# A change to a kernel

A Trainium2 kernel in Tile. Each change is traced through the code before it is run; then its result is given, and at the end why.

## The inputs

From the reference program:

~~~python
D_MODEL = 1024
BATCH = 1
SEQ = 1024
DEPTH = 1
GRID_W = 64
HEAD_DIM = 64
N_HEADS_DIL = 8
N_HEADS_NA = 8
WIDTH_DIL = N_HEADS_DIL * HEAD_DIM
WIDTH_NA = N_HEADS_NA * HEAD_DIM
DIL_PATTERNS = ((128, 1), (512, 4), (2048, 16))
QUERY_BLOCK = 64
NA_ROWS_MAX = 8
NA_COLS = 16
T5_BUCKETS = 32
T5_MAX_DISTANCE = 1024
D_FF = 2816
CONV_WIDTH = 3
RMS_EPS = 1e-6
IN_SPLITS = (WIDTH_DIL, WIDTH_DIL, WIDTH_DIL, WIDTH_NA, WIDTH_NA, WIDTH_NA, D_MODEL, D_MODEL)
IN_COLS = sum(IN_SPLITS)
kernel_name = "hybrid_dilated_neighbourhood_gated_encoder"
_drawn_inputs = setup_inputs
def setup_inputs(seed: int = 0) -> dict:
    key = jax.random.key(seed)
    ks = jax.random.split(key, 20)
    f32 = jnp.float32
    nrm = lambda k, shape, s: (jax.random.normal(k, shape, f32) * s)
    return {
        "x": nrm(ks[0], (BATCH, SEQ, D_MODEL), 1.0),
        "c": nrm(ks[1], (BATCH, D_MODEL), 1.0),
        "w_ada": nrm(ks[2], (DEPTH, D_MODEL, 6 * D_MODEL), D_MODEL ** -0.5),
        "b_ada": nrm(ks[3], (DEPTH, 6 * D_MODEL), 0.02),
        "g_mix": 1.0 + nrm(ks[4], (DEPTH, D_MODEL), 0.02),
        "w_in": nrm(ks[5], (DEPTH, D_MODEL, IN_COLS), D_MODEL ** -0.5),
        "rel_bias": nrm(ks[6], (T5_BUCKETS, N_HEADS_DIL), 0.5),
        "na_rpb": nrm(ks[7], (DEPTH, N_HEADS_NA, 2 * NA_ROWS_MAX - 1, 2 * NA_COLS - 1), 0.5),
        "w_branch_dil": nrm(ks[8], (DEPTH, WIDTH_DIL, D_MODEL), WIDTH_DIL ** -0.5),
        "w_branch_na": nrm(ks[9], (DEPTH, WIDTH_NA, D_MODEL), WIDTH_NA ** -0.5),
        "w_out": nrm(ks[10], (DEPTH, D_MODEL, D_MODEL), D_MODEL ** -0.5),
        "g_ffn": 1.0 + nrm(ks[11], (DEPTH, D_MODEL), 0.02),
        "w_up": nrm(ks[12], (DEPTH, D_MODEL, 2 * D_FF), D_MODEL ** -0.5),
        "conv_w": nrm(ks[13], (DEPTH, CONV_WIDTH, 2 * D_FF), CONV_WIDTH ** -0.5),
        "conv_b": nrm(ks[14], (DEPTH, 2 * D_FF), 0.01),
        "w_down": nrm(ks[15], (DEPTH, D_FF, D_MODEL), D_FF ** -0.5),
        "g_final": 1.0 + nrm(ks[16], (D_MODEL,), 0.02),
    }
def setup_inputs(seed=0):
    import zlib
    import numpy as np
    out = dict(_drawn_inputs(seed))
    spreads = {}
    factors = {'g_mix': 8.0, 'g_ffn': 4.053, 'conv_b': 21.502, 'g_final': 8.289}
    for name, (base, spread) in spreads.items():
        noise = np.random.default_rng([zlib.crc32(name.encode()), seed]).standard_normal(out[name].shape)
        drawn = base * np.exp(spread * noise) if base else spread * noise
        out[name] = __import__('jax').numpy.asarray(drawn.astype(out[name].dtype))
    for name, factor in factors.items():
        out[name] = (out[name] * factor).astype(out[name].dtype)
    return out
~~~

## The kernel

This version passes the check below. Parts that the changes do not touch are left out, as marked.

~~~python
import contextlib
import math
import numpy as np
import concourse.bass as bass
from concourse import mybir
FT = mybir.dt.float32
FR = mybir.dt.float32r
AF = mybir.ActivationFunctionType
OP = mybir.AluOpType
PSUM = bass.MemoryType.PSUM
DRAM = bass.MemoryType.DRAM
S = 1024
D = 1024
KT = 8
FF = 22
EPS = 1e-6
NEG = -1e30
BIG = 3.0e38
G = 3
NA_T0 = (0, 2, 6, 10)
NA_NC = (6, 8, 8, 6)
def hybrid_encoder(tc, xT, c, w_ada, small, w_in, p1_bias, p23_bias, na_bias, ln2_mult, ident, w_br, w_out,
                   w_up, w_down, out):
    nc = tc.nc
    act, dve, pool, pe, sp = nc.scalar, nc.vector, nc.gpsimd, nc.tensor, nc.sync
    const = tc.alloc_tile_pool(name="const", bufs=1)
    wpool = tc.alloc_tile_pool(name="w", bufs=2)
    dram = tc.alloc_tile_pool(name="scr", bufs=1, space=DRAM)
    def f(ap):
        return ap.bitcast(FT)
    idt = const.tile([128, 128], FT, name="idt")
    sp.dma_start(idt, ident)
    sm = const.tile([128, 248], FT, name="sm")
    cs = const.tile([128, KT], FT, name="cs")
    sp.dma_start(cs, c)
    ones = const.tile([128, 1], FT, name="ones")
    dve.memset(ones, 1.0)
    ada = const.tile([128, 48], FT, name="ada")
    am1 = const.tile([128, KT], FT, name="am1")
    am2 = const.tile([128, KT], FT, name="am2")
    b_ada, g_mix, g_ffn, g_fin = sm[:, 0:48], sm[:, 48:56], sm[:, 56:64], sm[:, 64:72]
    conv = sm[:, 72:248].rearrange("p (j m) -> p j m", j=4)
    def split(raw, hi, lo, lo_eng):
        act.activation(hi, raw, AF.Copy)
        lo_eng.tensor_tensor(lo, raw, f(hi), OP.subtract)
    def w_load(src):
        raw = wpool.tile([128, KT, 128], FT, name="wraw")
        sp.dma_start(raw, src)
        return raw
    def w_split(raw, lo_eng):
        hi = wpool.tile([128, KT, 128], FR, name="whi")
        lo = wpool.tile([128, KT, 128], FR, name="wlo")
        split(raw, hi, lo, lo_eng)
        return hi, lo
    def weights(src, lo_eng):
        return w_split(w_load(src), lo_eng)
    def product(psum, w, moving, k0=0, n=KT, ks=None):
        whi, wlo = w
        for k in ks or range(n):
            mhi, mlo = moving(k)
            pe.matmul(psum, whi[:, k0 + k], mhi, start=k == 0, stop=False)
            pe.matmul(psum, whi[:, k0 + k], mlo, start=False, stop=False)
            pe.matmul(psum, wlo[:, k0 + k], mhi, start=False, stop=k == n - 1)
    halves = [slice(0, 512), slice(512, 1024)]
    hpool = tc.alloc_tile_pool(name="h", bufs=1, side="right")
    h = {}
    ps_g = tc.alloc_tile_pool(name="psg", bufs=2, space=PSUM)
    qkpool = tc.alloc_tile_pool(name="qk", bufs=3)
    def add_sums(pcol, sq, first):
        for t in range(4):
            pe.matmul(pcol[:, t:t + 1], sq[:, t * 128:(t + 1) * 128], ones, start=first and t == 0, stop=not first and t == 3,
                      skip_group_check=True)
    def rstd_of(pcol, n):
        r = wpool.tile([128, KT], FT, name="rs", bufs=2)
        dve.tensor_scalar(r[:, :n], pcol[:, :n], 1.0 / D, EPS, OP.mult, OP.add)
        act.activation(r[:, :n], r[:, :n], AF.Sqrt)
        dve.reciprocal(r[:, :n], r[:, :n])
        return r
    def bcast(r, psum_pool, tag, n=4):
        pb = psum_pool.tile([128, 512], FT, name="pbc", tag=tag)
        for t in range(n):
            pe.transpose(pb[:, t * 128:(t + 1) * 128], r[:, t:t + 1].to_broadcast([128, 128]), idt)
        return pb
    def h_tile(dtype=FR):
        return hpool.tile([128, 512], dtype, name="h", bufs=32)
    def ada_load(j):
        wt = []
        for t in range(KT):
            wt.append(work.tile([128, 512], FT, name="wada", bufs=14))
            sp.dma_start(wt[t], w_ada[j][:, t])
        return wt
    def ada_sums(parts):
        pa = ps_s.tile([128, 4], FT, name="pada", bufs=1)
        for i, (w, col) in enumerate(parts):
            for m in range(4):
                pe.matmul(pa[:, m:m + 1], w[:, m * 128:(m + 1) * 128], col, start=i + m == 0,
                          stop=i == len(parts) - 1 and m == 3, skip_group_check=True)
        return pa
    def ada_bias(j, pa):
        dve.tensor_tensor(ada[:, 4 * j:4 * j + 4], pa, b_ada[:, 4 * j:4 * j + 4], OP.add)
    def ada_rows(wt, ts, acc=None):
        for t in ts:
            if acc is None:
                acc = wt[t]
                dve.tensor_scalar(acc, acc, cs[:, t:t + 1], None, OP.mult)
            else:
                dve.scalar_tensor_tensor(acc, wt[t], cs[:, t:t + 1], acc, OP.mult, OP.add)
    def ada_rows_pool(wt, ts=range(3), acc=None):
        for t in ts:
            act.activation(wt[t], wt[t], AF.Copy, scale=cs[:, t:t + 1])
            if acc is None:
                acc = t
            else:
                pool.tensor_tensor(wt[acc], wt[acc], wt[t], OP.add)
    def ada_join(wt, a=3, b=0):
        dve.tensor_tensor(wt[a], wt[a], wt[b], OP.add)
    def ada_chunk(j, wt):
        ada_rows(wt, range(KT))
        ada_bias(j, ada_sums([(wt[0], ones)]))
    def x_load(hf):
        x = []
        for k in range(KT):
            x.append(work.tile([128, 512], FT, name="xl", bufs=1) if hf + k == KT else h_tile(FT))
            sp.dma_start(x[k], xT[k][:, halves[hf]])
        return x
    def squares(x, eng):
        accs = [work.tile([128, 512], FT, name="sq", bufs=2) for _ in range(2)]
        for k in range(KT):
            acc = accs[k // 4]
            sq = work.tile([128, 512], FT, name="mt", bufs=4) if k % 4 else acc
            act.activation(sq, x[k], AF.Square)
            if k % 4:
                eng[k // 4].tensor_tensor(acc, acc, sq, OP.add)
        pcol = ps_s.tile([128, KT], FT, name="pcol")
        add_sums(pcol, accs[0], True)
        add_sums(pcol, accs[1], False)
        return pcol
    def norm_bcast(pcol):
        return bcast(rstd_of(pcol, 4), ps_s, "pbc")
    def to_sbuf(pb):
        bc = work.tile([128, 512], FT, name="mt", bufs=4)
        act.activation(bc, pb, AF.Copy)
        return bc
    def scale_x(x, pb, bc, ks, e):
        for k in ks:
            e.tensor_tensor(x[k], x[k], pb if e is dve else bc, OP.mult)
    def modulate(x, hf, ks, lo_eng):
        for k in ks:
            a, b = am1[:, k:k + 1], ada[:, k:k + 1]
            hi, lo = h[hf, k] = h_tile(), h_tile()
            act.activation(hi, x[k], AF.Identity, bias=b, scale=a)
            t = work.tile([128, 512], FT, name="mt", bufs=4)
            dve.tensor_scalar(t, x[k], a, b, OP.mult, OP.add)
            lo_eng[k % 2].tensor_tensor(lo, t, f(hi), OP.subtract)
    def v_load(br, hv):
        return [w_load(w_in[(8, 20)[br] + 2 * hv + t]) for t in range(2)]
    def v_split(raws, lo_eng):
        hi = work.tile([128, KT, 256], FR, name="vwh")
        lo = work.tile([128, KT, 256], FR, name="vwl")
        for t in range(2):
            cc = slice(t * 128, t * 128 + 128)
            split(raws[t], hi[:, :, cc], lo[:, :, cc], lo_eng)
        return hi, lo
    va_s = dram.tile([S, 512], FT, name="vas")
    va_b = dram.tile([9, 128, 512], FT, name="vab")
    vb_c = dram.tile([S, 512], FT, name="vbc")
    vb_s = [dram.tile([64 * n, 512], FT, name=f"vb{cb}") for cb, n in enumerate(NA_NC)]
    g_scr = dram.tile([16, 128, S], FT, name="gs")
    o_scr = [dram.tile([4, 128, S], FT, name=n) for n in ("oa", "ob")]
    def v_product(st, w, p=None, ks=range(KT)):
        hi, lo = w
        p = ps_s.tile([128, 256], FT, name="pv", bufs=3) if p is None else p
        sc = slice(st % 4 * 128, st % 4 * 128 + 128)
        for k in ks:
            hhi, hlo = (t[:, sc] for t in h[st // 4, k])
            pe.matmul(p, hhi, hi[:, k], start=k == 0, stop=False)
            pe.matmul(p, hhi, lo[:, k], start=False, stop=False)
            pe.matmul(p, hlo, hi[:, k], start=False, stop=k == KT - 1)
        return p
    def v_out(br, hv, st, p):
        vs = work.tile([128, 256], FT, name="vs", bufs=3)
        act.activation(vs, p, AF.Copy)
        sp.dma_start((va_s, vb_c)[br][st * 128:st * 128 + 128, hv * 256:hv * 256 + 256], vs)
    work = tc.alloc_tile_pool(name="start", bufs=2, reuse_waits="tile")
    ps_s = tc.alloc_tile_pool(name="psst", bufs=1, space=PSUM, reuse_waits="tile")
    sig = work.tile([128, KT], FT, name="sig", bufs=1)
    act.activation(sig, cs, AF.Sigmoid)
    dve.tensor_tensor(cs, cs, sig, OP.mult)
    def am1_part(j):
        ks = slice(4 * j, 4 * j + 4)
        dve.scalar_tensor_tensor(am1[:, ks], ada[:, 8 + 4 * j:12 + 4 * j], 1.0, g_mix[:, ks], OP.add, OP.mult)
    with tc.manual_schedule(engines={e.engine for e in (sp, act, dve, pool, pe)}):
        x = [x_load(0)]
        sp.dma_start(sm, small)
        ada_w = {j: ada_load(j) for j in (2, 0)}
        qk_raw = [w_load(w_in[0]), w_load(w_in[4])]
        ada_w.update({j: ada_load(j) for j in (3, 1)})
        pcol = squares(x[0], (dve, dve))
        ada_rows(ada_w[2], range(2))
        pb = norm_bcast(pcol)
        ada_rows_pool(ada_w[2], range(2, 4))
        bc = to_sbuf(pb)
        ada_rows_pool(ada_w[2], (4,), 2)
        scale_x(x[0], pb, bc, range(4, 6), pool)
        ada_rows(ada_w[2], range(5, 7), ada_w[2][0])
        ada_join(ada_w[2], 0, 2)
        pa = ada_sums([(ada_w[2][7], cs[:, 7:8]), (ada_w[2][0], ones)])
        ada_rows_pool(ada_w[0])
        scale_x(x[0], pb, bc, range(6, 7), pool)
        scale_x(x[0], pb, bc, range(2), dve)
        ada_rows(ada_w[0], range(3, 6))
        ada_bias(2, pa)
        am1_part(0)
        ada_rows(ada_w[0], (6,), ada_w[0][3])
        ada_join(ada_w[0])
        ada_rows(ada_w[0], (7,), ada_w[0][3])
        pa = ada_sums([(ada_w[0][3], ones)])
        scale_x(x[0], pb, bc, range(2, 4), dve)
        qk_w = [w_split(raw, e) for raw, e in zip(qk_raw, (dve, pool))]
        ada_bias(0, pa)
        modulate(x[0], 0, range(4), (dve, dve))
        qk_psum = [ps_g.tile([128, 512], FT, name="pj") for _ in range(2)]
        for k in range(4):
            for p, w in zip(qk_psum, qk_w):
                product(p, w, lambda k: h[0, k], ks=[k])
        ada_rows_pool(ada_w[3])
        ada_rows(ada_w[3], range(3, 7))
        ada_join(ada_w[3])
        pa = ada_sums([(ada_w[3][7], cs[:, 7:8]), (ada_w[3][3], ones)])
        ada_rows_pool(ada_w[1])
        scale_x(x[0], pb, bc, range(7, 8), pool)
        ada_rows(ada_w[1], range(3, 7))
        v_raw = v_load(0, 0)
        x.append(x_load(1))
        v_w = v_split(v_raw, pool)
        ada_bias(3, pa)
        ada_join(ada_w[1])
        ada_rows(ada_w[1], (7,), ada_w[1][3])
        am1_part(1)
        pa = ada_sums([(ada_w[1][3], ones)])
        ada_bias(1, pa)
        modulate(x[0], 0, range(4, 8), (dve, dve))
        for k in range(4, 8):
            for p, w in zip(qk_psum, qk_w):
                product(p, w, lambda k: h[0, k], ks=[k])
        pvs = [v_product(0, v_w)]
        pcol = squares(x[1], (dve, pool))
        pvs.append(v_product(1, v_w, ks=range(4)))
        pb = norm_bcast(pcol)
        v_out(0, 0, 0, pvs[0])
        v_product(1, v_w, pvs[1], range(4, 8))
        bc = to_sbuf(pb)
        scale_x(x[1], pb, bc, range(0, 8, 2), dve)
        scale_x(x[1], pb, bc, range(1, 8, 2), pool)
        v_out(0, 0, 1, pvs[1])
        pvs += [v_product(st, v_w) for st in (2, 3)]
        modulate(x[1], 1, range(4), (dve, pool))
        for st in (2, 3):
            v_out(0, 0, st, pvs[st])
        modulate(x[1], 1, range(4, 8), (dve, pool))
        v_w = [v_w, v_split(v_load(0, 1), pool)]
        for j in (4, 5):
            ada_chunk(j, ada_load(j))
    def qk_tiles(br, pr, ws=None, ps=None):
        qt, kt = ((0, 4), (12, 16))[br]
        qs = [qkpool.tile([128, S], FR, name="qs") for _ in range(2)]
        ks = [qkpool.tile([128, S], FR, name="ks") for _ in range(2)]
        kl = qkpool.tile([128, S], FR, name="kl", bufs=2)
        qb = []
        def q_half(hf, w, p=None):
            cols = halves[hf]
            if p is None:
                p = ps_g.tile([128, 512], FT, name="pj")
                product(p, w, lambda k: h[hf, k])
            for i in range(2):
                a, b = slice(64 * i, 64 * i + 64), slice(64 - 64 * i, 128 - 64 * i)
                if br == 0:
                    parts = [(qs[i][:, cols], p)]
                else:
                    qv = qs[i].rearrange("p (c w r t) -> p r w c t", c=4, w=16, r=4)
                    pv = p.rearrange("p (r w c t) -> p r w c t", r=2, w=16, c=4)
                    parts = [(qv[:, cols.start // 256 + r], pv[:, r]) for r in range(2)]
                for d, pp in parts:
                    act.activation(d[a], pp[a], AF.Copy)
                    dve.tensor_tensor(d[b], pp[a], f(d[a]), OP.subtract)
        def q_blocks():
            for i in range(2):
                q = qkpool.tile([128, S], FR, name="qb", bufs=2)
                for r in range(4):
                    pool.tensor_scalar(q.rearrange("p (b r j) -> p r b j", b=8, r=4)[:, r],
                                       f(qs[i][:, 256 * r:256 * r + 256]).rearrange("p (b j) -> p b j", b=8), 1.0, None,
                                       OP.mult)
                qb.append(q)
        def k_half(hf, w, p=None):
            cols = halves[hf]
            if p is None:
                p = ps_g.tile([128, 512], FT, name="pj")
                product(p, w, lambda k: h[hf, k])
            for i in range(2):
                a, b = slice(64 * i, 64 * i + 64), slice(64 - 64 * i, 128 - 64 * i)
                act.activation(ks[i][a, cols], p[a], AF.Copy, scale=0.125)
                act.activation(ks[i][b, cols], p[a], AF.Copy, scale=0.125)
                dve.scalar_tensor_tensor(kl[a, cols], p[a], 0.125, f(ks[i][a, cols]), OP.mult, OP.subtract)
        if ws:
            for hf in range(2):
                q_half(hf, ws[0], None if hf else ps[0])
                k_half(hf, ws[1], None if hf else ps[1])
            q_blocks()
        else:
            w = weights(w_in[qt + pr], pool)
            for hf in range(2):
                q_half(hf, w)
            if br == 0:
                q_blocks()
            w = weights(w_in[kt + pr], pool)
            for hf in range(2):
                k_half(hf, w)
        return qs, ks, kl, qb
    def va_load(head, work):
        cc = slice(64 * head, 64 * head + 64)
        vr = work.tile([128, 17, 64], FT, name="vr", bufs=1)
        sp.dma_start(vr[:, 0:8], va_s.rearrange("(t p) n -> p t n", p=128)[:, :, cc])
        sp.dma_start(vr[:, 8:15], va_b[1:8].rearrange("j p n -> p j n")[:, :, cc])
        for x_, j in ((15, 0), (16, 8)):
            sp.dma_start(vr[0:64, x_], va_b[j, 0:64, cc])
        return vr
    def va_chunks(cc):
        v4 = va_s.rearrange("(r t) n -> r t n", r=4)[:, :, cc]
        for r in range(4):
            sp.dma_start(va_b[1:8, 32 * r:32 * r + 32, cc], v4[r, 16:240].rearrange("(j p) n -> j p n", p=32))
        for j, t0 in ((0, 0), (8, 240)):
            sp.dma_start(va_b[j, 0:64, cc].rearrange("(r p) n -> r p n", r=4), v4[:, t0:t0 + 16])
    def vb_load(head, work):
        cc = slice(64 * head, 64 * head + 64)
        vr = work.tile([128, 17, 64], FT, name="vr", bufs=1)
        for cb in range(4):
            n = NA_NC[cb]
            sp.dma_start(vr[:16 * n, 4 * cb:4 * cb + 4], vb_s[cb].rearrange("(g p) n -> p g n", g=4)[:, :, cc])
        return vr
    def vb_chunks(cc):
        for cb in range(4):
            t0, n = NA_T0[cb], NA_NC[cb]
            for r in range(4):
                sp.dma_start(vb_s[cb].rearrange("(w r t) n -> r w t n", r=4, t=n)[r, :, :, cc],
                             vb_c[256 * r:256 * r + 256, cc].rearrange("(w t) n -> w t n", t=16)[:, t0:t0 + n])
    qk = qk_tiles(0, 0, qk_w, qk_psum)
    for br in range(2):
        for hv in range(2):
            w = v_split(v_load(br, hv), pool) if br else v_w[hv]
            for st in range(8):
                if br + hv or st > 3:
                    v_out(br, hv, st, v_product(st, w))
            (va_chunks, vb_chunks)[br](slice(hv * 256, hv * 256 + 256))
            for j in range(2):
                jj = 4 + 4 * br + 2 * hv + j
                if jj > 5:
                    ada_chunk(jj, ada_load(jj))
    dve.scalar_tensor_tensor(am2, ada[:, 32:40], 1.0, g_ffn, OP.add, OP.mult)
    work.release()
    ps_s.release()
    ps_a = tc.alloc_tile_pool(name="psa", bufs=2, space=PSUM, reuse_waits="tile")
    def finish_o(po, dst):
        act.activation(dst, po[64:128], AF.Copy)
        dve.tensor_tensor(dst, po[0:64], dst, OP.add)
    def block_chunks(b):
        lo, hi = 32 * b - 16, 32 * b + 16
        if b == 0:
            return ((16, 48), (0, 16)), 192, 192
        if b == 7:
            return ((240, 256), (208, 240)), 0, 192
        return ((lo, hi), (hi, hi + 32)), 64, 256
    def attend_dil(pr, qk, work):
        qs, ks, kl, qb = qk
        u = [work.tile([128, S], FT, name=n) for n in ("u1", "u23")]
        st = work.tile([128, 2, 4, 8], FT, name="st")
        for i in range(2):
            head = 2 * pr + i
            a = slice(64 * i, 64 * i + 64)
            k4 = ks[i].rearrange("p (r t) -> p r t", r=4)
            l4 = kl.rearrange("p (r t) -> p r t", r=4)
            bt = work.tile([128, 768], FT, name="bias", bufs=2)
            sp.dma_start(bt[:, 0:384], p1_bias[head])
            sp.dma_start(bt[:, 384:768], p23_bias[head])
            pool.tensor_tensor(bt[:, 384:768], bt[:, 384:768], lnm, OP.add)
            vr = va_load(head, work)
            vv = work.tile([128, 17, 128], FR, name="vv")
            for m, cs_ in ((128, slice(0, 15)), (64, slice(15, 17))):
                act.activation(vv[:m, cs_, 0:64], vr[:m, cs_], AF.Copy)
                pool.tensor_tensor(vv[:m, cs_, 64:128], vr[:m, cs_], f(vv[:m, cs_, 0:64]), OP.subtract)
            def softmax(d, bias, pp, mi, li):
                dve.tensor_tensor_reduce(pp, d, bias, -1.0, BIG, OP.add, OP.min, mi)
                act.activation(pp, pp, AF.Exp, bias=mi, scale=-1.0, accum_out=li)
            def split_t(pt, m=128, c0=0, c1=512, tt=None):
                th, tl = tt or (work.tile([128, 512], FR, name="th", bufs=3), work.tile([128, 512], FR, name="tl", bufs=3))
                act.activation(th[:m, c0:c1], pt[:m, c0:c1], AF.Copy)
                dve.tensor_tensor(tl[:m, c0:c1], pt[:m, c0:c1], f(th[:m, c0:c1]), OP.subtract)
                return th, tl
            for r in range(4):
                s = ps_a.tile([128, 512], FT, name="S")
                P = work.tile([128, 2, 256], FT, name="P", bufs=5)
                for g in range(2):
                    d = s[:, 256 * g:256 * g + 256]
                    qc = slice(256 * r + 128 * g, 256 * r + 128 * g + 128)
                    kc = slice(256 * r, 256 * r + 256)
                    pe.matmul(d, qs[i][:, qc], ks[i][:, kc], start=True, stop=False)
                    pe.matmul(d, qs[i][a, qc], kl[a, kc], start=False, stop=True)
                    e = 2 * r + g
                    softmax(d, bt[:, 512 - 128 * g:768 - 128 * g], P[:, g], st[:, i, 2, e:e + 1], st[:, i, 3, e:e + 1])
                pt = ps_a.tile([128, 512], FT, name="T")
                for kc in range(2):
                    for g in range(2):
                        pe.transpose(pt[:, 256 * kc + 128 * g:256 * kc + 128 * g + 128],
                                     P[:, g, 128 * kc:128 * kc + 128], idt)
                tt = split_t(pt)
                if r % 2 == 0:
                    po = ps_a.tile([128, 512], FT, name="O")
                for kc in range(2):
                    for x_, t in enumerate(tt):
                        pe.matmul(po[:, 256 * (r % 2):256 * (r % 2) + 256], vv[:, 2 * r + kc],
                                  t[:, 256 * kc:256 * kc + 256], start=kc == 0 and x_ == 0, stop=kc == 1 and x_ == 1)
                if r % 2:
                    dst = u[1][a, 256 * r - 256:256 * r + 256]
                    finish_o(po, dst)
            at = {}
            po = [None, None]
            for n, bs in enumerate(((0, 7), (1, 2), (3, 4), (5, 6))):
                s = ps_a.tile([128, 512], FT, name="S")
                P = work.tile([128, 2, 256], FT, name="P", bufs=5)
                for x_, b in enumerate(bs):
                    chunks, off, w = block_chunks(b)
                    d = s[:, 256 * x_:256 * x_ + w]
                    qc = slice(128 * b, 128 * b + 128)
                    if w == 256:
                        (t0, _), (_, t1) = chunks
                        keys = [(d, slice(t0, t1), 32)]
                    else:
                        keys = [(d[:, c:c + 4 * (t1 - t0)], slice(t0, t1), t1 - t0)
                                for c, (t0, t1) in zip((0, 4 * (chunks[0][1] - chunks[0][0])), chunks)]
                    for dd, ts, t in keys:
                        pe.matmul(dd, qb[i][:, qc], k4[:, :, ts].rearrange("p r (c t) -> p c r t", t=t), start=True,
                                  stop=False)
                        pe.matmul(dd, qb[i][a, qc], l4[a, :, ts].rearrange("p r (c t) -> p c r t", t=t), start=False,
                                  stop=True)
                    softmax(d, bt[:, off:off + w], P[:, x_, :w], st[:, i, 0, b:b + 1], st[:, i, 1, b:b + 1])
                    at[b] = P[:, x_]
                if n == 0:
                    continue
                grp = ((0, 8, 1), (2, 3), (4, 5), (6, 7))[n - 1] if n < 3 else (4, 5, 6, 7)
                for js in ([grp] if n < 3 else [(4, 5), (6, 7)]):
                    pt = ps_a.tile([128, 512], FT, name="T")
                    c0, where = 0, {}
                    for j in js:
                        where[j] = c0
                        for b in (j - 1, j):
                            if 0 <= b < 8:
                                m = 64 if j in (0, 8) else 128
                                o = {(0, 0): 128, (0, 1): 0, (7, 7): 64, (7, 8): 0}.get((b, j), 128 * (j - b))
                                pe.transpose(pt[:m, c0:c0 + 128], at[b][:, o:o + m], idt)
# ... lines 459 to 464 left out
                    for j in js:
# ... lines 466 to 468 left out
                        for part in parts:
                            z = part[0] // 4
                            fresh = po[z] is None
                            if fresh:
                                po[z] = ps_a.tile([128, 512], FT, name="O")
# ... lines 474 to 482 left out
        xs = work.tile([128, 2, 2, 8], FT, name="xs")
        for r in range(4):
            for q in range(4):
                dve.tensor_copy(xs[32 * r:32 * r + 32, :, :, q:8:4], st[32 * q:32 * q + 32, :, 2:4, 2 * r:2 * r + 2])
        fa = work.tile([128, 2, 2, 8], FT, name="fa")
        fb = work.tile([128, 2, 2, 8], FT, name="fb")
        fl = work.tile([128, 2, 8], FT, name="fl")
        dve.tensor_tensor(fl, st[:, :, 0], xs[:, :, 0], OP.min)
        dve.tensor_tensor(fa[:, 0], fl, st[:, :, 0], OP.subtract)
        dve.tensor_tensor(fa[:, 1], fl, xs[:, :, 0], OP.subtract)
        act.activation(fa, fa, AF.Exp)
        dve.tensor_tensor(fb[:, 0], fa[:, 0], st[:, :, 1], OP.mult)
        dve.tensor_tensor(fb[:, 1], fa[:, 1], xs[:, :, 1], OP.mult)
        dve.tensor_tensor(fl, fb[:, 0], fb[:, 1], OP.add)
# ... lines 497 to 499 left out
        fx = work.tile([128, 2, 8], FT, name="fx")
# ... lines 501 to 503 left out
        for g, fac in ((0, fa[:, 0]), (1, fx)):
            for z in range(2):
                fw = work.tile([128, 4, 2, 64], FT, name="P", bufs=5)
                act.activation(fw, fac[:, :, 4 * z:4 * z + 4].rearrange("p i b -> p b i")
                               .rearrange("p b (i o) -> p b i o", o=1).to_broadcast([128, 4, 2, 64]), AF.Copy)
                pt = ps_a.tile([128, 512], FT, name="T")
# ... lines 510 to 518 left out
    def attend_na(pr, qk, work):
        qs, ks, kl, qb = qk
        oT = work.tile([128, S], FT, name="u1")
        for i in range(2):
            head = 2 * pr + i
            a = slice(64 * i, 64 * i + 64)
            kv, lv = (t.rearrange("p (r w t) -> p w r t", r=4, w=16) for t in (ks[i], kl))
            st = work.tile([128, 2, 8], FT, name="stb")
            vr = vb_load(head, work)
            vv = work.tile([128, 17, 128], FR, name="vv")
# ... lines 529 to 533 left out
            for cb in range(4):
                t0, n = NA_T0[cb], NA_NC[cb]
                kn = 48 * n
                bt = work.tile([128, 768], FT, name="bias", bufs=2)
                sp.dma_start(bt[:, :2 * kn], na_bias[head][:, col:col + 2 * kn])
                P = work.tile([128, 2, 384], FT, name="P", bufs=5)
                for R in range(2):
                    s = ps_a.tile([128, 512], FT, name="S")
# ... lines 542 to 548 left out
                    dve.tensor_tensor_reduce(pp, d, bt[:, kn * R:kn * R + kn], -1.0, BIG, OP.add, OP.min,
                                             st[:, 0, e:e + 1])
                    act.activation(pp, pp, AF.Exp, bias=st[:, 0, e:e + 1], scale=-1.0, accum_out=st[:, 1, e:e + 1])
                col += 2 * kn
                dve.reciprocal(st[:, 1, 2 * cb:2 * cb + 2], st[:, 1, 2 * cb:2 * cb + 2])
                for R in range(2):
                    pp = P[:, R, :kn]
                    (pool, dve)[R].tensor_scalar(pp, pp, st[:, 1, 2 * cb + R:2 * cb + R + 1], None, OP.mult)
                pn[cb] = P
            for pair in ((0, 3), (1, 2)):
                m = 16 * NA_NC[pair[0]]
                t3 = []
                spots = [[(cb, 0, 0), (cb, 1, 0), (cb, 1, 1), (cb, 3, 1)] for cb in pair]
                spots.append([(pair[0], 2, 0), (pair[0], 2, 1), (pair[1], 2, 0), (pair[1], 2, 1)])
                for sp4 in spots:
                    pt = ps_a.tile([128, 512], FT, name="T")
                    for x_, (cb, g, R) in enumerate(sp4):
                        pe.transpose(pt[:m, 128 * x_:128 * x_ + 128], pn[cb][:, R, m * (g - R):m * (g - R) + m], idt)
                    th = work.tile([128, 512], FR, name="th", bufs=3)
                    tl = work.tile([128, 512], FR, name="tl", bufs=3)
                    act.activation(th[:m], pt[:m], AF.Copy)
                    dve.tensor_tensor(tl[:m], pt[:m], f(th[:m]), OP.subtract)
                    t3.append((th, tl))
                po = ps_a.tile([128, 512], FT, name="O")
                for y, cb in enumerate(pair):
# ... lines 574 to 586 left out
    def gate_tile(t, work):
        w = weights(w_in[24 + t], pool)
        for hf, cols in enumerate(halves):
            p = ps_g.tile([128, 512], FT, name="pj")
            product(p, w, lambda k: h[hf, k])
            g = work.tile([128, 512], FT, name="gs")
            act.activation(g, p, AF.Copy)
            sp.dma_start(g_scr[t][:, cols], g)
    with tc.tile_pool(name="at", bufs=2, reuse_waits="tile") as work:
        lnm = work.tile([128, 384], FT, name="lnm", bufs=1)
# ... lines 597 to 607 left out
    ps = tc.alloc_tile_pool(name="ps", bufs=1, space=PSUM, reuse_waits="tile")
    mxpool = tc.alloc_tile_pool(name="mx", bufs=1, side="right", reuse_waits="tile")
    def half_tile(dtype=FT):
        return mxpool.tile([128, 512], dtype, name="x2", bufs=16)
    def load_x(src, hf, m):
        x = half_tile()
        sp.dma_start(x, src[m][:, halves[hf]])
        return x
    x2 = [[load_x(xT, hf, m) for m in range(KT)] for hf in range(2)]
    mpool = tc.alloc_tile_pool(name="mg", bufs=1, side="right", reuse_waits="tile")
    ms = [mpool.tile([128, KT, S], FR, name=n) for n in ("mhi", "mlo")]
    def o_operands(br, tp):
        o = [tp.tile([128, 4, S], FR, name=f"o{br}{n}") for n in ("hi", "lo")]
        for hf in range(2):
            for pr in range(4):
                raw = opool.tile([128, 512], FT, name="oraw", bufs=4)
                sp.dma_start(raw, o_scr[br][pr][:, halves[hf]])
                split(raw, o[0][:, pr, halves[hf]], o[1][:, pr, halves[hf]], dve)
        return o
    opool = tc.alloc_tile_pool(name="o", bufs=1, reuse_waits="tile")
    o = [o_operands(0, opool)]
    with tc.tile_pool(name="gate", bufs=1, reuse_waits="tile") as work:
        o.append(o_operands(1, work))
        for m in range(KT):
            w = weights(w_br[m], pool)
            for hf in range(2):
                sg = []
                for br in range(2):
                    g = work.tile([128, 512], FT, name="g", bufs=4)
                    sp.dma_start(g, g_scr[8 * br + m][:, halves[hf]])
                    act.activation(g, g, AF.Sigmoid)
                    p = ps.tile([128, 512], FT, name="pj", bufs=6)
                    product(p, w, lambda k: [t[:, k, halves[hf]] for t in o[br]], 4 * br, 4)
                    dve.tensor_tensor(g, p, g, OP.mult)
                    sg.append(g)
                dve.tensor_tensor(sg[0], sg[0], sg[1], OP.add)
                split(sg[0], ms[0][:, m, halves[hf]], ms[1][:, m, halves[hf]], dve)
    opool.release()
    def operand(t, hi, lo, lo_eng):
        act.activation(hi, t, AF.Copy)
        lo_eng.tensor_tensor(lo, t, f(hi), OP.subtract)
    STEPS = (("11", "B11"), ("S2", "T2"), ("S1", "T1"), ("S3", "T3"), ("12", "B21"), ("S4", "B22"), ("22", "T4"))
    names = tuple(b for _, b in STEPS)
    def a_operands(raw, n, work, st):
# ... lines 652 to 654 left out
        def pair(src, names, hi, lo):
            split(src, hi, lo, pool)
            for i, name in enumerate(names):
                st[name] = (hi[:, i], lo[:, i])
        pool.tensor_tensor(S1, a21, a22, OP.add)
        pool.tensor_tensor(S2, S1, a11, OP.subtract)
        pool.tensor_tensor(a21, a11, a21, OP.subtract)
        hi, lo = (wpool.tile([128, KT, 128], FR, name=t).rearrange("p (a b) m -> p a b m", a=2)[:, :, :n]
# ... lines 663 to 665 left out
        hi, lo = (work.tile([128, 2, n, 128], FR, name=t, bufs=3) for t in ("wsh", "wsl"))
# ... lines 667 to 669 left out
        hi, lo = (work.tile([128, 2, n, 128], FR, name=t, bufs=3) for t in ("wsh", "wsl"))
# ... lines 671 to 675 left out
    def products(st, n, moving, done, seq=range(7)):
        p, c = {}, {}
        def bank(x_):
            p[x_] = ps.tile([128, 512], FT, name="pj", bufs=6)
            return p[x_]
        def tmp(x_):
            c[x_] = wide()
            return c[x_]
        for j in seq:
            a, b = STEPS[j]
            x_ = "abcdacd"[j]
            psum = bank(x_) if j < 4 else p[x_]
            whi, wlo = st[a]
            for k in range(n):
                bhi, blo = moving(b, k)
# ... lines 691 to 713 left out
    def reserve(tile_pool, tags):
        for name, size, bufs in tags:
            tile_pool.tile([128, size // 4], FT, name=name, bufs=bufs)
    keep = tc.alloc_tile_pool(name="keep", bufs=1, reuse_waits="tile")
    reserve(keep, (("wc", 2048, 5), ("big", 4096, 9)))
    def wide(dtype=FT):
        return keep.tile([128, 512], dtype, name="wc", bufs=5)
    def big(shape, dtype=FT):
        return keep.tile(shape, dtype, name="big", bufs=9)
    movs = {g0: {} for g0 in range(0, 9, G)}
    rest = (9, 10, 20, 21)
    def moved(n, src):
        hi, lo = ((work2 if n in ("B11", "T2", "T1", "T3") else work1).tile(
            [128, 512], FR, name=n + e, bufs=G) for e in "hl")
        operand(src, hi, lo, dve)
        return hi, lo
    def a_load(i):
        ra = big([128, S])
        sp.dma_start(ra, a_scr[i])
        return ra
    def b_operands(g0, mov):
# ... lines 735 to 743 left out
        for n, src in (("B11", 0), ("T2", 1), ("T1", None), ("T3", 0), ("B21", 2), ("B22", 3), ("T4", 2)):
            mov[n] = []
            for k in range(G):
# ... lines 747 to 749 left out
                if n == "T4":
                    dve.tensor_tensor(b21, b21, t2, OP.subtract)
                mov[n].append(moved(n, t1[k] if n == "T1" else b[k][src]))
            yield
    def end_operands(ends):
        ra = [a_load(i) for i in rest]
        yield
        yield
        spots = [(hf, i) for hf in range(2) for i in range(4)]
        for j in range(7):
            for x_, (hf, i) in enumerate(spots):
                if x_ // G == j:
                    ends[hf, i] = moved(names[j], ra[i][:, halves[hf]])
            yield
    def acc(m, hf, src):
        xx = x3[m, hf]
        dve.scalar_tensor_tensor(xx, src, ada[:, 40 + m:41 + m], xx, OP.mult, OP.add)
    jobs = [(g0, q) for g0 in range(0, 9, G) for q in range(4)]
    def down_load(g0, q):
        raw = []
        for i in range(2):
            r = wpool.tile([128, KT, 128], FT, name="wraw").rearrange("p (a b) m -> p a b m", a=2)[:, :, :G]
            sp.dma_start(r, w_down[q + 4 * i].rearrange("p (a b) m -> p a b m", a=2)[:, :, g0:g0 + G])
            raw.append(r)
        return raw
    oppool = tc.alloc_tile_pool(name="ops", bufs=1, reuse_waits="tile")
    ops = {n: [oppool.tile([128, 4, 512], FR, name=n + e) for e in ("hi", "lo")] for n in ("B21", "B11")}
    x_scr = dram.tile([KT, 128, S], FT, name="xs")
    a_scr = dram.tile([FF, 128, S], FT, name="as")
# ... lines 779 to 781 left out
    def shifted(src, b, hi, lo):
        act.activation(hi, src, AF.Identity, bias=b)
        dve.scalar_tensor_tensor(lo, src, b, f(hi), OP.add, OP.subtract)
    def out_tile(hf, m, sqa, scaled):
        cols = halves[hf]
        w = weights(w_out[m], dve)
        p = ps.tile([128, 512], FT, name="pj", bufs=6)
# ... lines 789 to 798 left out
    def up_load(t):
        raw = []
        for i in range(2):
            r = big([128, KT, 128]) if t % 2 else wpool.tile([128, KT, 128], FT, name="wraw")
            sp.dma_start(r, w_up[t + FF * i])
            raw.append(r.rearrange("p (a b) m -> p a b m", a=2))
        return raw
    raw = [big([128, 2, 512]) for _ in range(4)]
# ... lines 807 to 810 left out
    pcol = ps.tile([128, KT], FT, name="pcol")
    add_sums(pcol, sqa, True)
    add_sums(pcol, sq, False)
    bc = bcast(rstd_of(pcol, 4), ps, "pbc")
    for k in range(KT):
        dve.tensor_tensor(m1[k], m1[k], bc, OP.mult)
        hi, lo = ops[("B11", "B21")[k // 4]]
        shifted(m1[k], shift2[:, k:k + 1], hi[:, k % 4], lo[:, k % 4])
    m2 = []
    sqa = wide()
    for m in range(KT - 1):
        m2.append(half_tile())
        out_tile(1, m, sqa, m2[m])
    sts = [{} for _ in range(FF)]
    late_mm = contextlib.ExitStack()
    late_mm.enter_context(tc.manual_schedule(engines={pe.engine}))
    m2.append(half_tile())
    sq = out_tile(1, KT - 1, sqa, m2[KT - 1])
    mpool.release()
    oppool2 = tc.alloc_tile_pool(name="ops2", bufs=1, side="right", reuse_waits="tile")
    for n in ("T2", "T1", "T3"):
        ops[n] = [oppool2.tile([128, 4, 512], FR, name=n + e) for e in ("hi", "lo")]
    late = {n: [] for n in ("B22", "T4")}
    with tc.tile_pool(name="up", bufs=2, reuse_waits="tile") as work:
        def conv_in(y, t, hf, src):
            act.activation(y[:, halves[hf]], src, AF.Identity, bias=conv[:, 3, t:t + 1], scale=conv[:, 1, t:t + 1])
        def conv_taps(y, t, ph):
            w0, w2 = conv[:, 0, t:t + 1], conv[:, 2, t:t + 1]
            def tap(dst, src, wt):
                dve.scalar_tensor_tensor(y[:, dst], src, wt, y[:, dst], OP.mult, OP.add)
            tap(slice(256, 768), ph[0], w0)
            tap(slice(768, 1024), ph[1][:, 0:256], w0)
            tap(slice(1, 256), ph[1][:, 256:511], w0)
            tap(slice(0, 256), ph[0][:, 256:512], w2)
            tap(slice(256, 768), ph[1], w2)
            tap(slice(768, 1023), ph[0][:, 1:256], w2)
        def up_products(t, st, seq=range(7)):
            u, ys = [{}, {}], {i: big([128, S]) for i in range(2) if t == FF - 1}
            def done(i, hf, src):
# ... lines 850 to 858 left out
                if len(u[0]) + len(u[1]) == 4:
                    act.activation(ys[1], ys[1], AF.Gelu_apprx_tanh)
                    dve.tensor_tensor(ys[0], ys[0], ys[1], OP.mult)
                    sp.dma_start(a_scr[t], ys[0])
            return products(st, 4, lambda n, k: late[n][k] if n in late else (ops[n][0][:, k], ops[n][1][:, k]), done,
                            seq)
        raw = {t: up_load(t) for t in range(2)}
# ... lines 866 to 872 left out
        def advance(g):
            for j in g:
                if j >= 0:
                    return j
        pcol = ps.tile([128, KT], FT, name="pcol")
        add_sums(pcol, sqa, True)
        next(gens[0])
        add_sums(pcol, sq, False)
        advance(gens[0])
        bc = bcast(rstd_of(pcol, 4), ps, "pbc")
        advance(gens[1])
        advance(gens[0])
# ... lines 885 to 887 left out
        def t_scale(k):
            for i in (k, 4 + k):
                dve.tensor_tensor(m2[i], m2[i], bc, OP.mult)
        def t_diffs(k):
            dve.tensor_tensor(m1[k], m2[k], m1[k], OP.subtract)
            dve.tensor_tensor(t2[k], m2[4 + k], m1[k], OP.subtract)
        def t_split(n, k, src, b):
            shifted(src, b, ops[n][0][:, k], ops[n][1][:, k])
        with tc.manual_schedule(engines={act.engine, dve.engine, pool.engine}):
# ... lines 897 to 908 left out
            for k in range(4):
                late["B22"].append((half_tile(FR), half_tile(FR)))
                shifted(m2[4 + k], shift2[:, 4 + k:5 + k], *late["B22"][k])
            for k in range(4):
                late["T4"].append((half_tile(FR), half_tile(FR)))
                operand(m1[4 + k], *late["T4"][k], pool)
        for g in gens:
            advance(g)
        late_mm.close()
        for t in range(FF):
# ... lines 919 to 926 left out
            for j in gens[t] if t < 2 else up_products(t, sts[t]):
# ... lines 928 to 934 left out
                if t == FF - 1 and j == 3:
                    oppool2.release()
                    work2 = tc.alloc_tile_pool(name="down2", bufs=1, side="right", reuse_waits="tile")
# ... lines 938 to 946 left out
    work1 = tc.alloc_tile_pool(name="down", bufs=1, reuse_waits="tile")
# ... lines 948 to 966 left out
    for hf in range(2):
        cols = halves[hf]
        for m in range(KT):
            raw = wpool.tile([128, KT, 128], FT, name="wraw")
            sp.dma_start(raw[:, :4].rearrange("p (a b) m -> p a b m", a=2),
                         w_down[m].rearrange("p (a b) m -> p a b m", a=2)[:, :, 9:11])
            whi = wpool.tile([128, KT, 128], FR, name="whi")
            wlo = wpool.tile([128, KT, 128], FR, name="wlo")
            split(raw[:, :4], whi[:, :4], wlo[:, :4], dve)
            p = ps.tile([128, 512], FT, name="pj", bufs=6)
# ... lines 977 to 988 left out
        pcol = ps.tile([128, KT], FT, name="pcol")
        add_sums(pcol, sqa, True)
        add_sums(pcol, sq, False)
        bc = bcast(rstd_of(pcol, 4), ps, "pbc")
        for m in range(KT):
            xx = x3[m, hf]
            dve.scalar_tensor_tensor(xx, xx, g_fin[:, m:m + 1], bc, OP.mult, OP.mult)
            sp.dma_start(out[m][:, cols], xx)
    for p in (work2, mxpool, work1, keep, ps, dram, wpool, const):
        p.release()
_POS = np.array([4 * t + r for r in range(4) for t in range(256)])
def _bucket(rel):
    n, exact = 16, 8
    a = np.abs(rel)
    af = np.maximum(a, 1).astype(np.float32)
    large = exact + (np.log(af / np.float32(exact)) / np.float32(math.log(1024 / exact))
                     * np.float32(n - exact)).astype(np.int32)
    large = np.minimum(large, n - 1)
    return np.where(rel > 0, n, 0) + np.where(a < exact, a, large)
def _p1_index():
    p = np.arange(128)[:, None]
    def window(u0, u1):
        r, u = np.divmod(np.arange(4 * (u1 - u0)), u1 - u0)
        rel = 4 * (u0 + u - 16 - p % 32) + r - p // 32
        return np.where(np.abs(rel) <= 64, _bucket(rel), 32)
    return np.concatenate([window(32, 48), window(0, 32), window(32, 64), window(16, 32)], axis=1)
def _p23_index():
    p, u = np.arange(128)[:, None], np.arange(384)[None, :]
    dt = u - 128 - p
    near, far = np.abs(dt) <= 64, dt % 4 == 0
    return np.where(near | far, _bucket(4 * dt), 32), np.where(near & far, math.log(2.0), 0.0).astype(np.float32)
def _na_index():
    parts = []
    p = np.arange(128)[:, None]
    for cb in range(4):
        n = NA_NC[cb]
        for R in range(2):
# ... lines 1026 to 1030 left out
            idx = np.clip(kr - qr + 7, 0, 14) * 31 + np.clip(kc - qc, -15, 15) + 15
            parts.append(np.where(ok, idx, 15 * 31))
    return np.concatenate(parts, axis=1)
def _rows(w):
    k, n = w.shape[0] // 128, w.shape[1] // 128
    return w.reshape(k, 128, n, 128).transpose(2, 1, 0, 3)
def _cols(v):
    return v.reshape(-1, 128).T
# ... lines 1039 to 1061 left out
def kernel(**inputs):
# ... lines 1063 to 1068 left out
    args = {k: nc.dram_tensor(k, v.shape, mybir.dt.from_np(v.dtype), kind="ExternalInput").ap()
            for k, v in arrays.items()}
    out = nc.dram_tensor("out", (KT, 128, S), FT, kind="ExternalOutput").ap()
# ... lines 1072 to 1079 left out
~~~

## The check

Each version is built for the chip and then run in the instruction-level simulator with its race detector on. The run must end, and the outputs must be finite and agree with the reference within bounds. A version can fail by a data race, a semaphore race, a deadlock, NaN or inf, wrong values, a read of memory that it has not written, or a refusal by the build. The simulator fills memory that was never written with NaN and refuses most reads of bytes that still belong to an earlier tile. Tile gives a tile its slot at its first write; tiles of one tag take their slots in the order in which the code first writes them, while other ready work may be reordered; a deadlock over slots is found when the kernel is built.

## Change 1, to the kernel above

~~~diff
--- before.py
+++ after.py
@@ -199,14 +199,13 @@
         ada_rows(ada_w[2], range(2))
         pb = norm_bcast(pcol)
         ada_rows_pool(ada_w[2], range(2, 4))
+        ada_rows(ada_w[2], range(4, 7), ada_w[2][0])
         bc = to_sbuf(pb)
-        ada_rows_pool(ada_w[2], (4,), 2)
-        scale_x(x[0], pb, bc, range(4, 6), pool)
-        ada_rows(ada_w[2], range(5, 7), ada_w[2][0])
+        scale_x(x[0], pb, bc, range(4, 5), pool)
         ada_join(ada_w[2], 0, 2)
         pa = ada_sums([(ada_w[2][7], cs[:, 7:8]), (ada_w[2][0], ones)])
         ada_rows_pool(ada_w[0])
-        scale_x(x[0], pb, bc, range(6, 7), pool)
+        scale_x(x[0], pb, bc, range(5, 7), pool)
         scale_x(x[0], pb, bc, range(2), dve)
         ada_rows(ada_w[0], range(3, 6))
         ada_bias(2, pa)
@@ -216,7 +215,7 @@
         ada_rows(ada_w[0], (7,), ada_w[0][3])
         pa = ada_sums([(ada_w[0][3], ones)])
         scale_x(x[0], pb, bc, range(2, 4), dve)
-        qk_w = [w_split(raw, e) for raw, e in zip(qk_raw, (dve, pool))]
+        qk_w = [w_split(raw, pool) for raw in qk_raw]
         ada_bias(0, pa)
         modulate(x[0], 0, range(4), (dve, dve))
         qk_psum = [ps_g.tile([128, 512], FT, name="pj") for _ in range(2)]
@@ -232,7 +231,7 @@
         ada_rows(ada_w[1], range(3, 7))
         v_raw = v_load(0, 0)
         x.append(x_load(1))
-        v_w = v_split(v_raw, pool)
+        v_w = [v_split(v_raw, pool)]
         ada_bias(3, pa)
         ada_join(ada_w[1])
         ada_rows(ada_w[1], (7,), ada_w[1][3])
@@ -243,24 +242,26 @@
         for k in range(4, 8):
             for p, w in zip(qk_psum, qk_w):
                 product(p, w, lambda k: h[0, k], ks=[k])
-        pvs = [v_product(0, v_w)]
-        pcol = squares(x[1], (dve, pool))
-        pvs.append(v_product(1, v_w, ks=range(4)))
+        v_raw = v_load(0, 1)
+        ada_w = {j: ada_load(j) for j in (4, 5)}
+        pvs = [v_product(0, v_w[0])]
+        pcol = squares(x[1], (dve, dve))
+        pvs.append(v_product(1, v_w[0], ks=range(4)))
         pb = norm_bcast(pcol)
         v_out(0, 0, 0, pvs[0])
-        v_product(1, v_w, pvs[1], range(4, 8))
+        v_product(1, v_w[0], pvs[1], range(4, 8))
         bc = to_sbuf(pb)
         scale_x(x[1], pb, bc, range(0, 8, 2), dve)
         scale_x(x[1], pb, bc, range(1, 8, 2), pool)
         v_out(0, 0, 1, pvs[1])
-        pvs += [v_product(st, v_w) for st in (2, 3)]
+        pvs += [v_product(st, v_w[0]) for st in (2, 3)]
         modulate(x[1], 1, range(4), (dve, pool))
         for st in (2, 3):
             v_out(0, 0, st, pvs[st])
         modulate(x[1], 1, range(4, 8), (dve, pool))
-        v_w = [v_w, v_split(v_load(0, 1), pool)]
+        v_w.append(v_split(v_raw, pool))
         for j in (4, 5):
-            ada_chunk(j, ada_load(j))
+            ada_chunk(j, ada_w[j])
     def qk_tiles(br, pr, ws=None, ps=None):
         qt, kt = ((0, 4), (12, 16))[br]
         qs = [qkpool.tile([128, S], FR, name="qs") for _ in range(2)]
~~~

### Trace

1. The diff, hunk by hunk.
   - Hunk 1: row 4 of `ada_w[2]` moves from the pool helper to `ada_rows(ada_w[2], range(4, 7), ada_w[2][0])` on dve. Pool now scales x[0] tile 4 early and tiles 5, 6 later. Tags: wada, h.
   - Hunk 2: both `w_split` calls for qk use pool for the low part. Tags: wraw, whi, wlo.
   - Hunk 3: `v_w` becomes a one-element list.
   - Hunk 4: `v_load(0, 1)` and the loads of `ada_w` for j = 4 and 5 move ahead of `v_product(0, ...)`. `squares(x[1], ...)` uses dve twice. `v_w[0]` is used throughout, then `v_w.append(...)`; the chunks read `ada_w[j]`. Tags: wraw, wada, vwh, vwl, sq, mt, vs; the sp queue order changes.

2. Hunk 1 values: is each of the eight rows of j=2 summed once? `ada_rows(..., range(2))` puts rows 0 and 1 in wt[0]. `ada_rows_pool(..., range(2, 4))` scales rows 2 and 3 on act, and pool adds row 3 into wt[2]. The new call adds rows 4, 5, 6 into wt[0]; it passes an existing acc, so the first-trip multiply branch is not taken. `ada_join(ada_w[2], 0, 2)` adds wt[2] into wt[0]. Row 7 enters through `cs[:, 7:8]` in the matmul. All eight rows are counted once.

3. Hunk 1 coverage of x[0]: the pool ranges are 4, then 5 and 6, then the untouched `range(7, 8)`; dve takes `range(2)` and `range(2, 4)`. Eight tiles are each multiplied once. Pool uses `bc`, the SBUF copy written by `to_sbuf`, so it never touches PSUM. `modulate(x[0], 0, range(4, 8), ...)` comes after all of them. This closes.

4. Hunk 2: does pool get a legal operand, and can the order block? `lo_eng.tensor_tensor(lo, raw, f(hi), OP.subtract)` has SBUF operands only. Pool's earlier work needs x[0], bc and wada tiles, none of which depends on the qk low parts. The two wraw tiles occupy both slots until this split; `v_load(0, 0)` follows in code and its slots wait only for the split. No cycle here.

5. Hunks 3 and 4, names: `v_w[0]` is a (hi, lo) pair, which is what `v_product` unpacks. After the append `v_w` has two entries, matching `v_w[hv]` in the later loop. `v_raw` is rebound after its first pair was split. The second `v_load` needs both wraw slots, which are freed when `v_split` of the first pair has run on act and pool, earlier in code. The vwh and vwl tags inherit bufs=2 from the pool, so two pairs fit. `squares` on dve twice adds in SBUF only. These close.

6. Hunk 4, wada slots: can sixteen tiles be loaded before any is consumed? The tag is `name="wada", bufs=14`. The order of first writes is j = 2, 0, 3, 1, 4, 5, eight tiles each. By the end of j=1 all 32 earlier tiles have their readers coded before the new loads, so they can all be released. `ada_load(4)` then holds 8 slots and `ada_load(5)` rows 0 to 5 hold 6 more: 8 + 6 = 14. Row 6 of j=5 needs a slot held by a tile of j=4 or of j=5. The earliest release of any of these comes from `ada_chunk(4, ...)`, for example row 1, once dve has run `scalar_tensor_tensor(acc, wt[1], ...)`. That is the end of the manual block.

7. Is that wait harmless, as it was for j=2 and 0? There, sixteen tiles also exceeded 14, but dve and act consumed j=2 without needing a later sp load. Here, what stands behind row 6 on sp? The block is `tc.manual_schedule` with sp, act, dve, pool and pe all listed, so each of their queues keeps code order. After `ada_load(5)` sp has the four stores of `v_out(0, 0, st, ...)`: `sp.dma_start((va_s, vb_c)[br]...., vs)`. None can issue while sp waits for row 6.

8. Does something dve needs depend on those stores? `v_out` writes `vs = work.tile([128, 256], FT, name="vs", bufs=3)` with `act.activation(vs, p, AF.Copy)`.
   - st=0: first slot, act proceeds, store held on sp.
   - st=1: second slot, act proceeds.
   - st=2: third slot, act proceeds.
   - st=3: no slot; the first is released only by the st=0 store, which is behind row 6 on sp.
   
   The PSUM side does not stop earlier: pv has three buffers and act frees the first at st=0, before the fourth product. So act reaches the st=3 copy and stops there.

9. What is behind that copy on act? `modulate(x[1], 1, range(4, 8), (dve, pool))`, whose first line per k is `act.activation(hi, x[k], AF.Identity, ...)`. For k=4, `lo_eng[k % 2]` is dve, and `tensor_tensor(lo, t, f(hi), OP.subtract)` on dve needs that hi. In dve's code order this subtract comes before `ada_chunk(4, ada_w[4])`. So dve never reaches the rows of j=4.

10. The cycle: sp row 6 of j=5 waits for a wada slot; that slot waits for dve's chunk 4; dve waits for hi of k=4 from act; act waits for a vs slot; the vs slot waits for the st=0 store; that store is behind row 6 on sp. Could another release break it? Every j=4 and j=5 tile is first read inside `ada_chunk`, so none goes free earlier. In the old code the four stores preceded the j=4 load, and chunk 4 came before the j=5 load, so no such edge existed.

11. Remaining place: `v_split(v_raw, pool)` at the end also follows the stuck act copy; its wraw loads precede `ada_load(4)` on sp and have arrived. It adds nothing to the cycle.

12. Weighing: arithmetic, names and engine legality close in steps 2 to 5. The cycle in step 10 rests on 14 wada slots, 3 vs slots, and fixed order on sp, act and dve, so it holds on every schedule and is a slot deadlock the build can find before any value is computed. The left-out lines do not touch this block. The forecast is a deadlock.

Verdict before the run: it deadlocks (chance of passing: 3 in 100).

### Result

The version deadlocked.

~~~text
DeadlockException: Deadlock detected!
Tile wada_477 (needed by I-478, InstDMACopy from kernel.py::90) is waiting for a slot of tag 'wada' (without tag= or offset=, a tile's tag is its name) of pool 'start' (bufs=14); all of that tag's slots are held by wada_449, wada_451, wada_453, wada_455, wada_457, wada_459, wada_461, wada_463, wada_465, wada_467, wada_469, wada_471, wada_473, wada_475.
Tile wraw_1219 (needed by I-1220, InstDMACopy from kernel.py::48) is waiting for a slot of tag 'wraw' (without tag= or offset=, a tile's tag is its name) of pool 'w' (bufs=2); all of that tag's slots are held by wraw_445, wraw_447.
Tile vs_664 (needed by I-665, InstActivation from kernel.py::182) is waiting for a slot of tag 'vs' (without tag= or offset=, a tile's tag is its name) of pool 'start' (bufs=3); all of that tag's slots are held by vs_559, vs_584, vs_661.
Tile pv_867 (needed by I-868, InstMatmult from kernel.py::176) is waiting for a slot of tag 'pv' (without tag= or offset=, a tile's tag is its name) of pool 'psst' (bufs=3); all of that tag's slots are held by pv_612, pv_811, pv_839.
If the tiles on a line above must be live at the same time, raise bufs= for their tag or give some of them another tag.
  line 1073, in kernel: with tile.TileContext(nc, schedule_with_timeline_sim=True) as tc:
~~~

## Trying a fix

Steps 6 to 10 found this fault. `wada_477` is row 6 of j=5; the 14 holders, `wada_449` to `wada_475`, are steps 6's 8 + 6 tiles, and `vs_664` is the stuck st=3 copy. The repair must put the j=5 loads behind the four stores, keeping j=4 early.

~~~diff
--- before.py
+++ after.py
@@ -244,5 +244,5 @@
                 product(p, w, lambda k: h[0, k], ks=[k])
         v_raw = v_load(0, 1)
-        ada_w = {j: ada_load(j) for j in (4, 5)}
+        ada_w = {4: ada_load(4)}
         pvs = [v_product(0, v_w[0])]
         pcol = squares(x[1], (dve, dve))
@@ -260,4 +260,5 @@
             v_out(0, 0, st, pvs[st])
         modulate(x[1], 1, range(4, 8), (dve, pool))
+        ada_w[5] = ada_load(5)
         v_w.append(v_split(v_raw, pool))
         for j in (4, 5):
~~~

The eight j=4 tiles fit in 14 slots once the j=1 rows are consumed, so all four stores can issue and act gets its `vs` slot. Rows 6 and 7 of j=5 then wait only for rows freed by `ada_chunk(4, ...)`, which needs nothing later on sp. The remaining risk is an order fault in the moved row sums or the early `v_load(0, 1)`; its two `wraw` slots depend only on the first `v_split`, so that risk is small. Chance of passing: 90 in 100.

The patched version passed the check.

The run confirms that the patched version builds and passes; it was not run on a chip. The patch cures the fault and gives up the early issue of all j=5 loads. "The repair must put the j=5 loads behind the four stores" is too strong: six fit early, so moving rows 6 and 7 would do. A fourth `vs` buffer would also break the cycle, if space allows; no run tested either, nor any hunk alone.

## Why change 1 failed

The deciding rule is slot reuse, which the message reports, together with the queue order that `tc.manual_schedule` implies inside its block for the engines it lists: a load that waits for a slot holds back every later store of the block on sp. Before the change, the `v_out` stores of this block stood ahead of both loads, and `ada_chunk(4, ...)` stood ahead of the j=5 load, so a load short of a slot held back nothing that dve needed to free one.

On a chip. The build stops while the instructions are being ordered, so no program exists and nothing reaches a chip.

The trace in hindsight. The forecast was right. Step 6 decided it by counting the slots, and steps 7 to 10 closed the loop; the message names the same tags. The result agrees with the fixed order of sp, act and dve that steps 7 to 9 assumed, though the message does not state it, and it fits step 11: `wraw_445` and `wraw_447` were already held. The patched version passed with the j=5 load behind the stores, which bears out that edge of step 10.

To carry over. When a load is hoisted inside a manually ordered block, count the tiles its tag holds before their first release, then check whether a load left waiting for a slot stands ahead, in its queue, of anything that the release depends on, directly or through other engines. Here it stood ahead of stores: act needed their buffers, and dve needed act.
